# A change to a kernel

A Trainium2 kernel in Tile for eight cores. Each change is traced through the code before it is run; then its result is given, and at the end why.

## The inputs

From the reference program:

~~~python
D_MODEL = 1024
BATCH = 1
SEQ = 256
DEPTH = 1
DN_HEADS = 8
DN_HEAD_DIM = 128
DN_WIDTH = DN_HEADS * DN_HEAD_DIM
DN_CONV = 4
DN_CHUNK = 64
MOBA_HEADS = 8
MOBA_HEAD_DIM = 128
MOBA_WIDTH = MOBA_HEADS * MOBA_HEAD_DIM
MOBA_BLOCK = 256
MOBA_TOPK = 3
MOBA_QCHUNK = 16
REL_BUCKETS = 32
REL_MAX_DIST = 2048
N_BRANCH = 2
SPLITS = (3 * DN_WIDTH, DN_WIDTH, DN_HEADS, DN_HEADS, 3 * MOBA_WIDTH, MOBA_WIDTH, N_BRANCH * D_MODEL)
D_IN_PROJ = sum(SPLITS)
NORM_EPS = 1e-6
NEG_INF = -1e30
kernel_name = 'hybrid_deltanet_moba_block'
_drawn_inputs = setup_float32
def setup_float32(seed: int = 0) -> dict:
    key = jax.random.key(0)
    ks = jax.random.split(key, 12)
    f32 = jnp.float32
    x = jax.random.normal(ks[0], (BATCH, SEQ, D_MODEL), f32)
    norm_pre_w = 1.0 + 0.1 * jax.random.normal(ks[1], (D_MODEL,), f32)
    w_in = jax.random.normal(ks[2], (D_MODEL, D_IN_PROJ), f32) * D_MODEL ** -0.5
    b_gate = 0.1 * jax.random.normal(ks[3], (N_BRANCH * D_MODEL,), f32)
    conv_w = jax.random.normal(ks[4], (DN_CONV, 3 * DN_WIDTH), f32) * DN_CONV ** -0.5
    dn_a_log = jnp.log(jax.random.uniform(ks[5], (DN_HEADS,), f32, minval=1.0, maxval=16.0))
    dt = jnp.exp(jax.random.uniform(ks[6], (DN_HEADS,), f32, minval=math.log(1e-3), maxval=math.log(1e-1)))
    dn_dt_bias = dt + jnp.log(-jnp.expm1(-dt))
    dn_onorm_w = 1.0 + 0.1 * jax.random.normal(ks[7], (DN_HEAD_DIM,), f32)
    rel_bias = 0.5 * jax.random.normal(ks[8], (REL_BUCKETS, MOBA_HEADS), f32)
    w_branch = jax.random.normal(ks[9], (N_BRANCH, DN_WIDTH, D_MODEL), f32) * DN_WIDTH ** -0.5
    w_out = jax.random.normal(ks[10], (D_MODEL, D_MODEL), f32) * D_MODEL ** -0.5
    norm_post_w = 1.0 + 0.1 * jax.random.normal(ks[11], (D_MODEL,), f32)
    return {'x': x, 'norm_pre_w': norm_pre_w, 'w_in': w_in, 'b_gate': b_gate, 'conv_w': conv_w,
            'dn_a_log': dn_a_log, 'dn_dt_bias': dn_dt_bias, 'dn_onorm_w': dn_onorm_w,
            'rel_bias': rel_bias, 'w_branch': w_branch, 'w_out': w_out, 'norm_post_w': norm_post_w}
def setup_float32(seed=0):
    import zlib
    import numpy as np
    out = dict(_drawn_inputs(seed))
    spreads = {}
    factors = {}
    for name, (base, spread) in spreads.items():
        noise = np.random.default_rng([zlib.crc32(name.encode()), seed]).standard_normal(out[name].shape)
        drawn = base * np.exp(spread * noise) if base else spread * noise
        out[name] = __import__('jax').numpy.asarray(drawn.astype(out[name].dtype))
    for name, factor in factors.items():
        out[name] = (out[name] * factor).astype(out[name].dtype)
    return out
def setup_inputs():
    return {k: jnp.asarray(v).astype(jnp.bfloat16) for k, v in setup_float32(0).items()}
~~~

## The kernel

This version passes the check below.

~~~python
import math
import numpy as np
import ml_dtypes
from concourse import mybir, bass
from concourse.masks import make_identity
F32 = mybir.dt.float32
BF = mybir.dt.bfloat16
ALU = mybir.AluOpType
ACT = mybir.ActivationFunctionType
AX = mybir.AxisListType
SCALE = 128.0 ** -0.5
NEG = -1e30
def input_shard_spec():
    all8 = ("core_a", "core_b", "hbm")
    return {
        "rel_bias": (None, all8),
        "dn_a_log": (all8,),
        "dn_dt_bias": (all8,),
        "w_branch": (None, None, all8),
        "w_out": (None, all8),
        "norm_post_w": (all8,),
    }
def _consts():
    p = np.arange(128)[:, None]
    f = np.arange(128)[None, :]
    J = (p + f == 127).astype(np.float32)
    up = f > p
    m8 = up & (p // 8 == f // 8)
    m32 = up & (p // 32 == f // 32) & ~m8
    m128 = up & (p // 32 != f // 32)
    blocks = [("m8", -1.0 * m8), ("m32", -1.0 * m32), ("m128", -1.0 * m128), ("J", J)]
    off = {}
    o = 0
    for nme, b in blocks:
        off[nme] = o
        o += b.shape[1]
    main = np.concatenate([np.asarray(b, np.float32) for _, b in blocks], 1).astype(ml_dtypes.bfloat16)
    n = np.arange(384)
    dist = 255 - n
    d = np.maximum(dist, 1).astype(np.float32)
    large = 16 + (np.log(d / np.float32(16)) / np.float32(math.log(128.0)) * np.float32(16)).astype(np.int32)
    bkt = np.where(np.maximum(dist, 0) < 16, np.maximum(dist, 0), np.minimum(large, 31))
    E = np.zeros((33, 384), np.float32)
    for b in range(32):
        E[b] = ((bkt == b) & (dist >= 0))
    E[32] = np.where(dist < 0, NEG, 0.0)
    return main, off, E.astype(ml_dtypes.bfloat16)
def kernel(tc, ins, outs):
    nc = tc.nc
    x, w = ins["x"], ins["w_in"]
    cnp, off, enp = _consts()
    cd = nc.inline_tensor(cnp, name="cblk")
    cd = cd.ap() if hasattr(cd, "ap") else cd
    ed = nc.inline_tensor(enp, name="eblk")
    ed = ed.ap() if hasattr(ed, "ap") else ed
    EN = mybir.EngineType
    with tc.sbuf_pool(name="sb", bufs=1) as pool, tc.psum_pool(name="ps", bufs=1) as pp, \
            tc.manual_schedule(engines={EN.PE, EN.Activation, EN.DVE, EN.SP, EN.Pool}):
        cnt = [0]
        def sb(shape, dt=BF, name=None):
            cnt[0] += 1
            return pool.tile(shape, dt, name=name or f"t{cnt[0]}")
        def ps(tag, shape=(128, 512), dt=F32, bufs=None):
            cnt[0] += 1
            kw = {} if bufs is None else {"bufs": bufs}
            return pp.tile(list(shape), dt, name=f"p{cnt[0]}", tag=tag, **kw)
        def pj():
            return ps("pj", bufs=2)
        def ms_():
            return ps("m", bufs=2)
        V, A, P, T, S = nc.vector, nc.scalar, nc.gpsimd, nc.tensor, nc.sync
        def mm(out, lhsT, rhs, start=True, stop=True):
            T.matmul(out, lhsT=lhsT, rhs=rhs, start=start, stop=stop, skip_group_check=True)
        def f2(t_):
            return t_[:].rearrange("p a b -> p (a b)")
        xt = sb([128, 2, 1024])
        prm = sb([12, 128])
        prm2 = sb([3, 128])
        prn = sb([9, 128])
        wbd = sb([128, 8, 16])
        scb = sb([128, 2])
        rel = sb([33, 1])
        Ec = sb([33, 384])
        C = sb([128, cnp.shape[1]], BF, "C")
        for t in range(2):
            A.dma_start(out=xt[:, t, :], in_=x[0, 128 * t:128 * t + 128, :])
        A.dma_start(out=prn[0:8, :], in_=ins["norm_pre_w"].rearrange("(k p) -> k p", p=128))
        A.preload_act_table_set("natural_log_exp_and_others")
        pid = S.partition_id()
        def wslice(base):
            t_ = sb([128, 8, 128])
            S.dma_start(out=t_[:], in_=w[:, bass.ds(pid * 128 + base, 128)].rearrange("(k p) c -> p k c", p=128))
            return t_
        wk = wslice(1024)
        S.dma_start(out=wbd[:], in_=w[:, 4096:4112].rearrange("(k p) c -> p k c", p=128))
        S.dma_start(out=prm[0:12, :], in_=ins["conv_w"].rearrange("t (i c) -> (t i) c", i=3)[:, bass.ds(pid * 128, 128)])
        S.dma_start(out=scb[:, 1:2], in_=ins["dn_dt_bias"].rearrange("(o e) -> o e", o=1).broadcast_to([128, 1]))
        S.dma_start(out=scb[:, 0:1], in_=ins["dn_a_log"].rearrange("(o e) -> o e", o=1).broadcast_to([128, 1]))
        wq = wslice(0)
        S.dma_start(out=C[:], in_=cd[:, :])
        wv = wslice(2048)
        S.dma_start(out=rel[0:32, :], in_=ins["rel_bias"][:, :])
        S.dma_start(out=Ec[:], in_=ed[:, :])
        wqb = wslice(4112)
        wkb = wslice(5136)
        wvb = wslice(6160)
        row = sb([1, 384])
        hk = sb([128, 256])
        ra = row[:]
        def c(nme):
            return C[:, off[nme]:off[nme] + 128]
        wrm = sb([128, 256])
        V.memset(wrm[:], 0.0)
        idb_ = sb([128, 128])
        idb = idb_[:]
        V.memset(idb, 0.0)
        ones = sb([128, 128])
        V.memset(ones[:], 1.0)
        V.memset(rel[32:33, :], 1.0)
        epsc = sb([128, 1], F32)
        V.memset(epsc[:], 1e-6)
        NG = sb([128, 256])
        V.memset(NG[:], 0.0)
        vpid = V.partition_id()
        make_identity(nc, idb, nomemset=True)
        UU = sb([128, 3, 128])
        P.memset(f2(UU), 1.0)
        for i in (0, 2):
            P.affine_select(out=UU[:, i, :], in_=UU[:, i, :], compare_op=ALU.is_ge, fill=0.0, base=0, pattern=[[1, 128]], channel_multiplier=-1)
        P.affine_select(out=NG[:, 128:256], in_=NG[:, 128:256], compare_op=ALU.is_ge, fill=NEG, base=0, pattern=[[1, 128]], channel_multiplier=-1)
        phalf = sb([128, 2, 2], F32)
        P.memset(phalf[:, 0, :], 0.5)
        P.memset(phalf[:, 1, :], -0.5)
        eh = float(np.float32(ml_dtypes.bfloat16(1e-6)))
        epk = sb([128, 1])
        P.memset(epk[:], 0.0)
        P.memset(epk[0:2, :], 1e-6 - eh)
        P.memset(epk[0:1, :], eh)
        pads = []
        for i in range(3):
            pad = sb([128, 259])
            P.memset(pad[:, 0:3], 0.0)
            pads.append(pad)
        qpad, kpad, vpad = pads
        pw = ms_()
        def warm(n, cols=256):
            for i in range(n):
                mm(pw[:, 0:cols], wrm[:, 0:128], wrm[:, 0:cols])
        warm(11)
        ssq = sb([128, 2], F32)
        junk = sb([128, 1024])
        junk2 = sb([128, 1024])
        V.scalar_tensor_tensor(junk2[:], xt[:, 0, :], 1.0, xt[:, 0, :], op0=ALU.mult, op1=ALU.mult, accum_out=ssq[:, 0:1])
        A.activation(junk[:], xt[:, 1, :], ACT.Square, accum_out=ssq[:, 1:2])
        px = [ps("I%d" % h, (128, 2, 512), BF) for h in range(4)]
        def xtr(t):
            for k in range(8):
                T.transpose(px[k // 2][:, k % 2, 128 * t:128 * t + 128], xt[:, t, 128 * k:128 * k + 128], idb)
        pT = pj()
        pTb = pT[:].bitcast(BF)
        xtr(0)
        T.transpose(pTb[:, 0:8], prn[0:8, :], idb_[0:8, 0:8])
        xtr(1)
        npc = sb([128, 8], F32)
        V.tensor_copy(npc[:], pTb[:, 0:8])
        hT = sb([128, 8, 256])
        def hev(k, eng):
            if eng == "A":
                A.activation(hT[:, k, :], px[k // 2][:, k % 2, 0:256], ACT.Copy, scale=npc[:, k:k + 1])
            else:
                V.tensor_scalar(hT[:, k, :], px[k // 2][:, k % 2, 0:256], npc[:, k:k + 1], None, ALU.mult)
        lr = sb([128, 2], F32)
        r = sb([128, 2], F32)
        eac = sb([128, 2], F32)
        wsel = sb([128, 8, 2])
        dr = sb([128, 2, 128])
        wbv = wbd[:].rearrange("p k (w h) -> p k w h", w=2)
        A.activation(lr[:], ssq[:], ACT.Ln, scale=1.0 / 1024, bias=epsc[:])
        hev(4, "A")
        A.activation(r[:], lr[:], ACT.Exp, scale=-0.5)
        hev(6, "A")
        A.activation(dr[:, 1, :], idb, ACT.Copy, scale=r[:, 1:2])
        A.activation(eac[:], scb[:], ACT.Exp)
        for k in (0, 1, 2, 3, 5):
            hev(k, "V")
        V.tensor_scalar(wsel[:, :, 0:1], wbv[:, :, 0, bass.ds(vpid, 1)], -1.0, None, ALU.mult)
        V.tensor_copy(wsel[:, :, 1:2], wbv[:, :, 1, bass.ds(vpid, 1)])
        hev(7, "V")
        P.tensor_scalar(dr[:, 0, :], idb, r[:, 0:1], 1.0, ALU.mult, ALU.mult)
        pk = pj()
        pbd = ms_()
        prb = ps("I0")
        pTc = ps("I1", (128, 1024), BF)
        mm(pbd[:, 0:4], wrm[:, 0:128], wrm[:, 0:4], True, False)
        def bd(k, last=False):
            for t in range(2):
                mm(pbd[:, 2 * t:2 * t + 2], hT[:, k, 128 * t:128 * t + 128], wsel[:, k, :], False, last and t == 1)
        def pkm(k, first=False, last=False):
            mm(pk[:, 0:256], wk[:, k, :], hT[:, k, :], first, last)
        for k in (0, 1, 4, 2, 3):
            pkm(k, k == 0)
        T.transpose(pTc[:, 0:12], prm[0:12, :], idb_[0:12, 0:12])
        for k in (0, 1, 4, 2, 3, 5, 6, 7):
            bd(k, k == 7)
        for t in range(2):
            mm(prb[:, 128 * t:128 * t + 128], ones[:], dr[:, t, :])
        for k in (5, 6, 7):
            pkm(k, False, k == 7)
        GG0 = ps("I2")
        GG1 = ps("I3")
        mm(GG0[:, 0:128], idb, NG[:, 128:256], True, False)
        mm(GG1[:, 0:256], idb, NG[:, 0:256], True, False)
        pc = sb([128, 12], F32)
        V.tensor_scalar(pc[:], pTc[:, 0:12], 0.5, None, ALU.mult)
        dg = sb([128, 12, 128])
        def tap(i, j, eng):
            o_ = dg[:, 3 * j + i, :]
            s_ = pc[:, 3 * j + i:3 * j + i + 1]
            if eng is P:
                P.tensor_scalar(o_, idb, s_, 1.0, ALU.mult, ALU.mult)
            elif eng is V:
                V.tensor_scalar(o_, idb, s_, None, ALU.mult)
            else:
                A.activation(o_, idb, ACT.Copy, scale=s_)
        tap(1, 0, P)
        tap(1, 1, P)
        tap(1, 3, A)
        scf = sb([128, 1], F32)
        nea = sb([128, 1], F32)
        V.tensor_copy(scf[:], scb[:, 1:2])
        V.tensor_scalar(nea[:], eac[:, 0:1], -1.0, None, ALU.mult)
        zz = sb([128, 2, 2], F32)
        V.tensor_tensor(zz[:].rearrange("p w t -> p t w"), pbd[:, 0:4].rearrange("p (t w) -> p t w", t=2),
                        r[:].rearrange("p (t o) -> p t o", o=1).to_broadcast([128, 2, 2]), ALU.mult)
        ee = sb([128, 2, 2], F32)
        A.activation(f2(ee), f2(zz), ACT.Exp)
        rb = sb([128, 256], F32)
        A.copy(rb[:], prb[:, 0:256])
        rbb = sb([128, 256])
        el = sb([128, 2, 2], F32)
        nz = sb([128, 2], F32)
        V.tensor_scalar(el[:, 1, :], ee[:, 1, :], eac[:, 1:2], 1e18, ALU.mult, ALU.min)
        V.tensor_scalar(el[:, 0, :], ee[:, 0, :], 1e18, None, ALU.min)
        V.tensor_tensor(kpad[:, 3:259], pk[:, 0:256], rb[:], ALU.mult)
        V.tensor_scalar(nz[:], zz[:, 1, :], scf[:], nea[:], ALU.add, ALU.mult)
        tap(1, 2, V)
        lz = sb([128, 2, 2], F32)
        A.activation(f2(lz), f2(el), ACT.Ln, bias=1.0)
        A.preload_act_table_set("exp_and_others")
        hN = sb([128, 8, 256])
        for k in (7, 6, 5):
            P.tensor_tensor(hN[:, k, :], hT[:, k, :], rb[:], ALU.mult)
        def hn(k):
            V.tensor_tensor(hN[:, k, :], hT[:, k, :], rbb[:], ALU.mult)
        g = sb([128, 2], F32)
        ghl = sb([128, 2, 2])
        V.scalar_tensor_tensor(g[:], lz[:, 1, :], nea[:], nz[:], op0=ALU.mult, op1=ALU.min)
        V.scalar_tensor_tensor(ghl[:, 0, :], lz[:, 1, :], nea[:], nz[:], op0=ALU.mult, op1=ALU.min)
        lb = sb([128, 2], F32)
        V.tensor_tensor(lb[:], lz[:, 0, :], zz[:, 0, :], ALU.max)
        V.tensor_tensor(ghl[:, 1, :], g[:], ghl[:, 0, :], ALU.subtract)
        V.tensor_copy(rbb[:], rb[:])
        hn(0)
        def projmm(p_, wt, h_, ks=range(8), first=0, last=7):
            for k in ks:
                mm(p_[:, 0:256], wt[:, k, :], h_[:, k, :], k == first, k == last)
        def convmm(p_, pad, i):
            for tap_ in range(4):
                mm(p_[:, 256:512], dg[:, 3 * tap_ + i, :], pad[:, tap_:tap_ + 256], tap_ == 0, tap_ == 3)
        pq = pj()
        projmm(pq, wq, hT, range(0, 5))
        convmm(pk, kpad, 1)
        gb = lambda a, t: ghl[:, a, t:t + 1].to_broadcast([128, 128])
        pgc = ms_()
        projmm(pq, wq, hT, range(5, 6))
        for t in range(2):
            for a in range(2):
                mm(pgc[:, t:t + 1], UU[:, 0, :], ghl[:, a, t:t + 1], a == 0, a == 1)
        for a in range(2):
            mm(GG0[:, 0:128], gb(a, 0), UU[:, 0, :], False, a == 1)
        for a in range(2):
            mm(GG1[:, 128:256], gb(a, 1), UU[:, 2, :], False, False)
            mm(GG1[:, 0:128], gb(a, 0), ones[:], False, False)
            mm(GG1[:, 0:128], gb(a, 1), UU[:, 2, :], False, a == 1)
        projmm(pq, wq, hT, range(6, 8))
        ngc = sb([128, 2], F32)
        V.scalar_tensor_tensor(ngc[:], pgc[:, 0:2], -1.0, lb[:], op0=ALU.mult, op1=ALU.subtract)
        th = sb([128, 256], F32)
        A.activation(th[:], pk[:, 256:512], ACT.Tanh)
        D = sb([128, 384])
        A.activation(D[:, 0:128], GG0[:, 0:128], ACT.Exp, bias=ngc[:, 0:1])
        A.activation(D[:, 256:384], GG1[:, 128:256], ACT.Exp, bias=ngc[:, 1:2])
        A.activation(D[:, 128:256], GG1[:, 0:128], ACT.Exp, bias=ngc[:, 0:1])
        D8 = sb([128, 2, 128])
        P.tensor_tensor(D8[:, 0, :], D[:, 0:128], c("m8"), ALU.mult)
        P.tensor_tensor(D8[:, 1, :], D[:, 256:384], c("m8"), ALU.mult)
        P.tensor_tensor(hN[:, 4, :], hT[:, 4, :], rb[:], ALU.mult)
        kT = sb([128, 256])
        V.scalar_tensor_tensor(kT[:], th[:], 1.0, pk[:, 256:512], op0=ALU.add, op1=ALU.mult)
        hn(1)
        ksq = sb([128, 256])
        V.tensor_tensor(ksq[:], kT[:], kT[:], ALU.mult)
        hn(2)
        hn(3)
        pS = ps("I1")
        pv = ps("I0")
        po_ = (7, 0, 6, 1, 5, 2, 3, 4)
        mm(pS[:, 0:128], kT[:, 0:128], kT[:, 0:128])
        mm(pS[:, 256:384], kT[:, 128:256], kT[:, 128:256])
        mm(pS[:, 128:256], kT[:, 0:128], kT[:, 128:256])
        projmm(pv, wv, hN, po_[0:1], 7, 4)
        pss = ms_()
        for t in range(2):
            mm(pss[:, t:t + 1], ones[:], epk[:], True, False)
            mm(pss[:, t:t + 1], ksq[:, 128 * t:128 * t + 128], ones[:, 0:1], False, True)
        prow = ms_()
        mm(prow[0:1, 0:384], rel[:], Ec[:, 0:384])
        A.copy(row[:], prow[0:1, 0:384])
        projmm(pv, wv, hN, po_[1:8], 7, 4)
        wzb = wslice(7184)
        S.dma_start(out=hk[:], in_=bass.AP(tensor=ra.tensor, offset=ra.offset, ap=[[ra.ap[0][0], 1], [1, 128], [1, 256]]))
        S.dma_start(out=prm2[0:1, :], in_=ins["dn_onorm_w"].rearrange("(o e) -> o e", o=1))
        S.dma_start(out=prm2[1:3, :], in_=ins["b_gate"].rearrange("(i c) -> i c", i=2)[:, bass.ds(pid * 128, 128)])
        wza = wslice(3072)
        wg1 = wslice(9232)
        wg0 = wslice(8208)
        def kload(t_, ap):
            S.dma_start(out=t_[:], in_=ap.rearrange("(k p) c -> p k c", p=128))
            return t_
        wb1 = kload(sb([128, 8, 128]), ins["w_branch"][1])
        wb0 = kload(sb([128, 8, 128]), ins["w_branch"][0])
        wo = kload(sb([128, 8, 128]), ins["w_out"])
        wpb = sb([128, 128])
        S.dma_start(out=wpb[:], in_=ins["norm_post_w"].rearrange("(o e) -> o e", o=1).broadcast_to([128, 128]))
        cd_ = sb([128, 2], F32)
        cj = sb([128, 2], F32)
        V.reciprocal(cj[:], pss[:, 0:2])
        NT = sb([128, 384])
        blk = [0, 256]
        QQ = sb([128, 2, 2, 128])
        M32 = [sb([128, 128]) for _ in range(2)]
        M128 = [sb([128, 128]) for _ in range(2)]
        X1T = [sb([128, 128]) for _ in range(2)]
        for ch in range(2):
            V.scalar_tensor_tensor(QQ[:, ch, 1, :], pS[:, blk[ch]:blk[ch] + 128], cj[:, ch:ch + 1], D8[:, ch, :], op0=ALU.mult, op1=ALU.mult)
            P.tensor_tensor(X1T[ch][:], QQ[:, ch, 1, :], idb, ALU.add)
        for ch in range(2):
            V.transpose(QQ[:, ch, 0, :], QQ[:, ch, 1, :])
        V.tensor_copy(cd_[:], pss[:, 0:2])
        A.copy(vpad[:, 3:259], pv[:, 0:256])
        Sc = sb([128, 384])
        A.activation(Sc[:, 0:256], pS[:, 0:256], ACT.Copy, scale=cj[:, 0:1])
        A.activation(Sc[:, 256:384], pS[:, 256:384], ACT.Copy, scale=cj[:, 1:2])
        kn = sb([128, 2], F32)
        cv = [sb([128, 256], F32) for _ in range(4)]
        def masks():
            V.tensor_tensor(NT[:], Sc[:], D[:], ALU.mult)
            for ch in range(2):
                P.tensor_tensor(M32[ch][:], NT[:, blk[ch]:blk[ch] + 128], c("m32"), ALU.mult)
            for j in (2, 3):
                P.tensor_scalar(cv[j][:], vpad[:, j:j + 256], pc[:, 3 * j + 2:3 * j + 3], 1.0, ALU.mult, ALU.mult)
            P.tensor_tensor(cv[2][:], cv[2][:], cv[3][:], ALU.add)
        def m128(ch):
            P.tensor_tensor(M128[ch][:], NT[:, blk[ch]:blk[ch] + 128], c("m128"), ALU.mult)
        yb = sb([128, 2, 128])
        vs = sb([128, 2, 128])
        N21 = sb([128, 128])
        AT = sb([128, 384])
        qss = sb([128, 2], F32)
        qsr = sb([128, 2], F32)
        zsa = sb([128, 256], F32)
        gt = [sb([128, 256], F32) for _ in range(2)]
        pc2 = sb([128, 3], F32)
        pobl, zbl = [], []
        def filler():
            pqb = ms_()
            projmm(pqb, wqb, hN, range(0, 2))
            yield
            masks()
            V.tensor_tensor(qpad[:, 3:259], pq[:, 0:256], rb[:], ALU.mult)
            projmm(pqb, wqb, hN, range(2, 7))
            qbT = sb([128, 256])
            yield
            projmm(pqb, wqb, hN, range(7, 8))
            A.activation(qbT[:], pqb[:, 0:256], ACT.Copy, scale=SCALE)
            for j in (0, 1, 3):
                tap(0, j, V)
            pkb = ms_()
            projmm(pkb, wkb, hN, range(0, 4))
            yield
            projmm(pkb, wkb, hN, range(4, 8))
            V.tensor_scalar(cv[0][:], vpad[:, 0:256], pc[:, 2:3], None, ALU.mult)
            kbT = sb([128, 256])
            tap(0, 2, A)
            A.copy(kbT[:], pkb[:, 0:256])
            yield
            V.scalar_tensor_tensor(cv[1][:], vpad[:, 1:257], pc[:, 5:6], cv[0][:], op0=ALU.mult, op1=ALU.add)
            m128(0)
            P.tensor_tensor(cv[3][:], cv[1][:], cv[2][:], ALU.add)
            m128(1)
            P.tensor_tensor(kn[:], cd_[:], phalf[:, 0, :], ALU.pow)
            convmm(pq, qpad, 0)
            thq = sb([128, 256], F32)
            A.activation(thq[:], pq[:, 256:512], ACT.Tanh)
            yield
            qT = sb([128, 256])
            V.scalar_tensor_tensor(qT[:], thq[:], 1.0, pq[:, 256:512], op0=ALU.add, op1=ALU.mult)
            qsq = sb([128, 256])
            P.tensor_tensor(qsq[:], qT[:], qT[:], ALU.mult)
            psc = ms_()
            mm(psc[:, 0:128], c("J"), hk[:, 128:256], True, False)
            mm(psc[:, 0:128], qbT[:, 0:128], kbT[:, 0:128], False, True)
            mm(psc[:, 128:384], c("J"), hk[:], True, False)
            mm(psc[:, 128:384], qbT[:, 128:256], kbT[:], False, True)
            yield
            nmx = [sb([128, 1], F32) for _ in range(2)]
            V.reduce_max(nmx[0][:], psc[:, 0:128], axis=AX.X, negate=True)
            V.reduce_max(nmx[1][:], psc[:, 128:384], axis=AX.X, negate=True)
            thv = sb([128, 256], F32)
            A.activation(thv[:], cv[3][:], ACT.Tanh)
            sm = sb([128, 2], F32)
            Pm = sb([128, 384])
            A.activation(Pm[:, 0:128], psc[:, 0:128], ACT.Exp, bias=nmx[0][:], accum_out=sm[:, 0:1])
            pvb = pj()
            def vbmm(t, ks=range(8)):
                for k in ks:
                    mm(pvb[:, 128 * t:128 * t + 128], hN[:, k, 128 * t:128 * t + 128], wvb[:, k, :], k == 0, k == 7)
            vbmm(0)
            yield
            vT = sb([128, 256])
            V.scalar_tensor_tensor(vT[:], thv[:], 1.0, cv[3][:], op0=ALU.add, op1=ALU.mult)
            A.activation(Pm[:, 128:384], psc[:, 128:384], ACT.Exp, bias=nmx[1][:], accum_out=sm[:, 1:2])
            pA = ms_()
            mm(pA[:, 0:256], kT[:, 0:128], qT[:])
            mm(pA[:, 256:384], kT[:, 128:256], qT[:, 128:256])
            pvt = ps("pj", (128, 1024), BF, bufs=2)
            T.transpose(pvt[:, 256:384], NT[:, 128:256], idb)
            T.transpose(pvt[:, 384:387], prm2[0:3, :], idb_[0:3, 0:3])
            V.tensor_copy(N21[:], pvt[:, 256:384])
            V.scalar_tensor_tensor(AT[:, 0:256], pA[:, 0:256], cj[:, 0:1], D[:, 0:256], op0=ALU.mult, op1=ALU.mult)
            vbmm(1, range(0, 3))
            yield
            for t in range(2):
                T.transpose(pvt[:, 128 * t:128 * t + 128], vT[:, 128 * t:128 * t + 128], idb)
            vbmm(1, range(3, 6))
            for t in range(2):
                mm(pA[:, 384 + t:385 + t], qsq[:, 128 * t:128 * t + 128], ones[:, 0:1])
            V.tensor_scalar(qss[:], pA[:, 384:386], 128 * 128e-6, 128 * 128e-12, ALU.mult, ALU.add)
            P.tensor_tensor(qsr[:], qss[:], phalf[:, 0, :], ALU.pow)
            for t in range(2):
                A.activation(vs[:, t, :], pvt[:, 128 * t:128 * t + 128], ACT.Copy, scale=kn[:, t:t + 1])
            yield
            rsm = sb([128, 2], F32)
            V.reciprocal(rsm[:], sm[:])
            dsm = sb([128, 2, 128])
            for t in range(2):
                P.tensor_scalar(dsm[:, t, :], idb, rsm[:, t:t + 1], 1.0, ALU.mult, ALU.mult)
            vbmm(1, range(6, 8))
            vb = sb([128, 2, 128])
            A.copy(f2(vb), pvb[:, 0:256])
            pza = ms_()
            projmm(pza, wza, hN, range(0, 3))
            yield
            projmm(pza, wza, hN, range(3, 6))
            yield
            V.scalar_tensor_tensor(AT[:, 256:384], pA[:, 256:384], cj[:, 1:2], D[:, 256:384], op0=ALU.mult, op1=ALU.mult)
            projmm(pza, wza, hN, range(6, 8))
            thza = sb([128, 256], F32)
            pPT = ms_()
            yield
            A.activation(thza[:], pza[:, 0:256], ACT.Tanh, scale=0.5)
            yield
            PT = sb([128, 384])
            pzb = pj()
            projmm(pzb, wzb, hN, range(0, 1))
            yield
            projmm(pzb, wzb, hN, range(1, 7))
            V.tensor_scalar(pc2[:, 0:1], pvt[:, 384:385], 0.5 * 128.0 ** 0.5, None, ALU.mult)
            V.tensor_scalar(pc2[:, 1:3], pvt[:, 385:387], 0.5, None, ALU.mult)
            def zs(t):
                sl = slice(128 * t, 128 * t + 128)
                V.scalar_tensor_tensor(zsa[:, sl], thza[:, sl], 1.0, pza[:, sl], op0=ALU.add, op1=ALU.mult)
            zs(0)
            yield
            zs(1)
            yield
            projmm(pzb, wzb, hN, range(7, 8))
            thzb = sb([128, 256], F32)
            A.activation(thzb[:], pzb[:, 0:256], ACT.Tanh, scale=0.5)
            mm(pPT[:, 0:128], Pm[:, 0:128], dsm[:, 0, :])
            mm(pPT[:, 128:256], Pm[:, 128:256], dsm[:, 1, :])
            mm(pPT[:, 256:384], Pm[:, 256:384], dsm[:, 1, :])
            A.copy(PT[:], pPT[:, 0:384])
            pg = [ps("I1"), ms_()]
            projmm(pg[0], wg0, hN, range(0, 2))
            yield
            projmm(pg[0], wg0, hN, range(2, 4))
            pob = pj()
            pobl.append(pob)
            mm(pob[:, 0:256], vb[:, 0, :], PT[:, 0:256], True, False)
            mm(pob[:, 128:256], vb[:, 1, :], PT[:, 256:384], False, True)
            zb2 = sb([128, 256], F32)
            V.scalar_tensor_tensor(zb2[:], thzb[:], 1.0, pzb[:, 0:256], op0=ALU.add, op1=ALU.mult)
            zbl.append(zb2)
            projmm(pg[0], wg0, hN, range(4, 8))
            A.activation(gt[0][:], pg[0][:, 0:256], ACT.Tanh, scale=0.5, bias=pc2[:, 1:2])
            projmm(pg[1], wg1, hN)
            A.activation(gt[1][:], pg[1][:, 0:256], ACT.Tanh, scale=0.5, bias=pc2[:, 2:3])
            A.preload_act_table_set("natural_log_exp_and_others")
            yield
        def ybmul(t):
            V.scalar_tensor_tensor(yb[:, t, :], pobl[0][:, 128 * t:128 * t + 128], 0.5, zbl[0][:, 128 * t:128 * t + 128], op0=ALU.mult, op1=ALU.mult)
        fgen = filler()
        def fill():
            next(fgen, None)
        fill()
        yb_all = [sb([128, 8, 128]) for _ in range(2)]
        ya_all = [sb([128, 8, 128]) for _ in range(2)]
        m_all = [sb([128, 8, 128]) for _ in range(2)]
        s_all = [sb([128, 8, 2], F32) for _ in range(2)]
        fin_all = [sb([128, 8, 128]) for _ in range(2)]
        fo = sb([128, 2, 1024])
        mg = [sb([128, 128]) for _ in range(2)]
        m1 = [sb([128, 128], F32) for _ in range(2)]
        m0 = [sb([128, 128], F32) for _ in range(2)]
        fss = [sb([128, 2], F32) for _ in range(2)]
        ow = [sb([128, 128]) for _ in range(2)]
        REP = "R p f -> S p R f"
        coll = tc.collective(replica_groups=[list(range(8))],
                           shared_outs=[a_[:] for l_ in (yb_all, ya_all, m_all, s_all, fin_all) for a_ in l_], sems=10)
        cc = coll.__enter__()
        sem = list(cc.sems)
        def bcast(i, dst, src):
            return (sem[i], cc.remote_dma_broadcast_einops(dst[:], src, remote_sem=sem[i], repeat=REP), dst)
        def land(h_):
            cc.wait_inc(h_[0], h_[1], acquire=[h_[2][:]])
        def pair(ch, bank, L0, R0, L1, R1, out):
            p_ = ps("I%d" % (bank + ch))
            mm(p_[:, 0:128], L0, R0)
            mm(p_[:, 128:256], L1, R1)
            if ch == 0:
                V.tensor_copy(f2(out), p_[:, 0:256])
            else:
                A.copy(f2(out), p_[:, 0:256])
        def ystep(XT, Wm, WT, YT, B):
            py = [ps("I%d" % ch) for ch in range(2)]
            for ch in range(2):
                mm(py[ch][:, 0:128], idb, XT[ch], True, False)
            for ch in range(2):
                mm(py[ch][:, 0:128], Wm[ch], XT[ch], False, True)
                pb_ = ps("I%d" % (2 + ch))
                mm(pb_[:, 0:128], WT[ch], Wm[ch])
                A.copy(YT[ch][:], py[ch][:, 0:128])
                V.tensor_tensor(B[ch][:], pb_[:, 0:128], idb, ALU.add)
        two = range(2)
        t128 = lambda: [sb([128, 128]) for _ in two]
        t256 = lambda: [sb([128, 2, 128]) for _ in two]
        Q2 = t256()
        for ch in two:
            pair(ch, 2, QQ[:, ch, 1, :], QQ[:, ch, 0, :], QQ[:, ch, 0, :], QQ[:, ch, 1, :], Q2[ch])
        fill()
        YT, B = t128(), t128()
        ystep([X1T[ch][:] for ch in two], [Q2[ch][:, 0, :] for ch in two], [Q2[ch][:, 1, :] for ch in two], YT, B)
        fill()
        Xc = t256()
        for ch in two:
            pair(ch, 0, YT[ch][:], B[ch][:], B[ch][:], YT[ch][:], Xc[ch])
        fill()
        for lv, MT in enumerate((M32, M128)):
            W = t256()
            for ch in two:
                pair(ch, 2, MT[ch][:], Xc[ch][:, 0, :], Xc[ch][:, 0, :], MT[ch][:], W[ch])
            fill()
            YT, B = t128(), t128()
            ystep([Xc[ch][:, 1, :] for ch in two], [W[ch][:, 0, :] for ch in two], [W[ch][:, 1, :] for ch in two], YT, B)
            fill()
            if lv == 0:
                Xc = t256()
                for ch in two:
                    pair(ch, 0, YT[ch][:], B[ch][:], B[ch][:], YT[ch][:], Xc[ch])
            else:
                TT = t128()
                for ch in two:
                    p_ = ps("I%d" % ch)
                    mm(p_[:, 0:128], B[ch][:], YT[ch][:])
                    V.tensor_copy(TT[ch][:], p_[:, 0:128])
            fill()
        pu = ps("I2")
        mm(pu[:, 0:128], TT[0][:], vs[:, 0, :])
        pK = ps("I3")
        mm(pK[:, 0:128], N21[:], TT[1][:])
        po = [ps("I1")]
        V.tensor_copy(po[0][:, 128:129], qsr[:, 0:1])
        u1 = sb([128, 128])
        V.tensor_copy(u1[:], pu[:, 0:128])
        KT = sb([128, 128])
        A.activation(KT[:], pK[:, 0:128], ACT.Copy, scale=-1.0)
        fill()
        pu2 = ps("I0")
        po.append(ps("I2"))
        mm(pu2[:, 0:128], TT[1][:], vs[:, 1, :], True, False)
        mm(po[0][:, 0:128], AT[:, 0:128], u1[:])
        mm(pu2[:, 0:128], KT[:], u1[:], False, True)
        fill()
        V.tensor_copy(po[1][:, 128:129], qsr[:, 1:2])
        u2 = sb([128, 128])
        V.tensor_copy(u2[:], pu2[:, 0:128])
        ob_ = sb([128, 2, 128])
        oss = sb([128, 2], F32)
        ojk = sb([128, 129])
        fjk = sb([128, 4, 64])
        orr = sb([128, 2], F32)
        dor = sb([128, 2, 128])
        ya = [sb([128, 128]) for _ in range(2)]
        pya = [ps("I0"), ps("I3")]
        def o_sq(t):
            A.activation(ojk[:], po[t][:, 0:129], ACT.Square, accum_out=oss[:, t:t + 1])
            P.tensor_tensor(orr[:, t:t + 1], oss[:, t:t + 1], phalf[:, 1, 0:1], ALU.pow)
            if t == 0:
                fill()
            A.copy(ob_[:, t, :], po[t][:, 0:128])
        def o_d(t):
            V.tensor_scalar(dor[:, t, :], idb, orr[:, t:t + 1], None, ALU.mult)
            mm(pya[t][:, 0:128], ob_[:, t, :], dor[:, t, :])
        def o_y(t):
            V.scalar_tensor_tensor(ya[t][:], pya[t][:, 0:128], pc2[:, 0:1], zsa[:, 128 * t:128 * t + 128], op0=ALU.mult, op1=ALU.mult)
        o_sq(0)
        fill()
        mm(po[1][:, 0:128], AT[:, 128:256], u1[:], True, False)
        mm(po[1][:, 0:128], AT[:, 256:384], u2[:], False, True)
        o_sq(1)
        fill()
        o_d(0)
        fill()
        o_y(0)
        ha = [bcast(0, ya_all[0], ya[0][:])]
        fill()
        o_d(1)
        fill()
        o_y(1)
        ha.append(bcast(2, ya_all[1], ya[1][:]))
        hb = []
        for t in range(2):
            ybmul(t)
            hb.append(bcast(1 + 2 * t, yb_all[t], yb[:, t, :]))
        hm = [None, None]
        for t in range(2):
            land(ha[t])
            pa = ms_() if t == 0 else ps("I2")
            for k in range(8):
                mm(pa[:, 0:128], wb0[:, k, :], ya_all[t][:, k, :], k == 0, k == 7)
            V.scalar_tensor_tensor(m0[t][:], gt[0][:, 128 * t:128 * t + 128], 1.0, pa[:, 0:128], op0=ALU.add, op1=ALU.mult)
        for t in range(2):
            land(hb[t])
            pb = ps("I%d" % t)
            for k in range(8):
                mm(pb[:, 0:128], wb1[:, k, :], yb_all[t][:, k, :], k == 0, k == 7)
            V.scalar_tensor_tensor(m1[t][:], gt[1][:, 128 * t:128 * t + 128], 1.0, pb[:, 0:128], op0=ALU.add, op1=ALU.mult)
            V.tensor_tensor(mg[t][:], m0[t][:], m1[t][:], ALU.add)
            hm[t] = bcast(4 + t, m_all[t], mg[t][:])
        hs_ = [None, None]
        hf = [None, None]
        for t in range(2):
            land(hm[t])
            pout = [ps("I%d" % (2 * t + h)) for h in range(2)]
            for h in range(2):
                sl = slice(64 * h, 64 * h + 64)
                for k in range(8):
                    mm(pout[h][:, 0:64], m_all[t][:, k, :], wo[:, k, sl], k == 0, k == 7)
                A.activation(fjk[:, 2 * t + h, :], pout[h][:, 0:64], ACT.Square, scale=0.5, accum_out=fss[t][:, h:h + 1])
                V.scalar_tensor_tensor(ow[t][:, sl], pout[h][:, 0:64], 0.5, wpb[:, sl], op0=ALU.mult, op1=ALU.mult)
            hs_[t] = bcast(6 + t, s_all[t], fss[t][:])
            hf[t] = bcast(8 + t, fin_all[t], ow[t][:])
        a0, b0, a1 = 512, 768, 512
        fr = []
        def fscale(t):
            land(hs_[t])
            fsum = sb([128, 1], F32)
            V.reduce_sum(fsum[:], s_all[t][:].rearrange("p r h -> p (r h)"), axis=AX.X)
            fl = sb([128, 1], F32)
            A.activation(fl[:], fsum[:], ACT.Ln, scale=1.0 / 1024, bias=epsc[:])
            fr.append(sb([128, 1], F32))
            A.activation(fr[t][:], fl[:], ACT.Exp, scale=-0.5)
        o2 = [fin_all[t][:].rearrange("p r e -> p (r e)") for t in range(2)]
        def fstt(t, lo, hi):
            V.scalar_tensor_tensor(fo[:, t, lo:hi], o2[t][:, lo:hi], fr[t][:], xt[:, t, lo:hi], op0=ALU.mult, op1=ALU.add)
        def fact(t, lo, eng):
            os_ = sb([128, 1024 - lo])
            A.activation(os_[:], o2[t][:, lo:1024], ACT.Copy, scale=fr[t][:])
            return lambda: eng.tensor_tensor(fo[:, t, lo:1024], os_[:], xt[:, t, lo:1024], ALU.add)
        fscale(0)
        land(hf[0])
        fact(0, b0, P)()
        fscale(1)
        fstt(0, 0, a0)
        fstt(0, a0, b0)
        land(hf[1])
        v1 = fact(1, a1, V)
        fstt(1, 0, a1)
        v1()
        coll.__exit__(None, None, None)
        for q_, t, lo, hi in ((S, 0, 0, a0), (S, 0, a0, b0), (A, 0, b0, 1024), (S, 1, 0, a1), (S, 1, a1, 1024)):
            q_.dma_start(out=outs[0][0][128 * t:128 * t + 128, lo:hi], in_=fo[:, t, lo:hi])
~~~

## The check

Each version is built for the chip and then run in the instruction-level simulator with its race detector on. The run must end, and the outputs must be finite and agree with the reference within bounds. A version can fail by a data race, a semaphore race, a deadlock, NaN or inf, wrong values, a read of memory that it has not written, or a refusal by the build. The simulator fills memory that was never written with NaN and refuses most reads of bytes that still belong to an earlier tile. Tile gives a tile its slot at its first write; tiles of one tag take their slots in the order in which the code first writes them, while other ready work may be reordered; a deadlock over slots is found when the kernel is built.

## Change 1, to the kernel above

~~~diff
--- before.py
+++ after.py
@@ -97,8 +97,8 @@
         S.dma_start(out=scb[:, 1:2], in_=ins["dn_dt_bias"].rearrange("(o e) -> o e", o=1).broadcast_to([128, 1]))
         S.dma_start(out=scb[:, 0:1], in_=ins["dn_a_log"].rearrange("(o e) -> o e", o=1).broadcast_to([128, 1]))
         wq = wslice(0)
+        wv = wslice(2048)
         S.dma_start(out=C[:], in_=cd[:, :])
-        wv = wslice(2048)
         S.dma_start(out=rel[0:32, :], in_=ins["rel_bias"][:, :])
         S.dma_start(out=Ec[:], in_=ed[:, :])
         wqb = wslice(4112)
@@ -304,11 +304,11 @@
         hn(3)
         pS = ps("I1")
         pv = ps("I0")
-        po_ = (7, 0, 6, 1, 5, 2, 3, 4)
+        projmm(pv, wv, hT, range(0, 2))
         mm(pS[:, 0:128], kT[:, 0:128], kT[:, 0:128])
         mm(pS[:, 256:384], kT[:, 128:256], kT[:, 128:256])
         mm(pS[:, 128:256], kT[:, 0:128], kT[:, 128:256])
-        projmm(pv, wv, hN, po_[0:1], 7, 4)
+        projmm(pv, wv, hT, range(2, 3))
         pss = ms_()
         for t in range(2):
             mm(pss[:, t:t + 1], ones[:], epk[:], True, False)
@@ -316,7 +316,7 @@
         prow = ms_()
         mm(prow[0:1, 0:384], rel[:], Ec[:, 0:384])
         A.copy(row[:], prow[0:1, 0:384])
-        projmm(pv, wv, hN, po_[1:8], 7, 4)
+        projmm(pv, wv, hT, range(3, 8))
         wzb = wslice(7184)
         S.dma_start(out=hk[:], in_=bass.AP(tensor=ra.tensor, offset=ra.offset, ap=[[ra.ap[0][0], 1], [1, 128], [1, 256]]))
         S.dma_start(out=prm2[0:1, :], in_=ins["dn_onorm_w"].rearrange("(o e) -> o e", o=1))
@@ -347,7 +347,7 @@
         for ch in range(2):
             V.transpose(QQ[:, ch, 0, :], QQ[:, ch, 1, :])
         V.tensor_copy(cd_[:], pss[:, 0:2])
-        A.copy(vpad[:, 3:259], pv[:, 0:256])
+        V.tensor_tensor(vpad[:, 3:259], pv[:, 0:256], rb[:], ALU.mult)
         Sc = sb([128, 384])
         A.activation(Sc[:, 0:256], pS[:, 0:256], ACT.Copy, scale=cj[:, 0:1])
         A.activation(Sc[:, 256:384], pS[:, 256:384], ACT.Copy, scale=cj[:, 1:2])
@@ -377,7 +377,6 @@
             projmm(pqb, wqb, hN, range(0, 2))
             yield
             masks()
-            V.tensor_tensor(qpad[:, 3:259], pq[:, 0:256], rb[:], ALU.mult)
             projmm(pqb, wqb, hN, range(2, 7))
             qbT = sb([128, 256])
             yield
@@ -388,6 +387,7 @@
             pkb = ms_()
             projmm(pkb, wkb, hN, range(0, 4))
             yield
+            V.tensor_tensor(qpad[:, 3:259], pq[:, 0:256], rb[:], ALU.mult)
             projmm(pkb, wkb, hN, range(4, 8))
             V.tensor_scalar(cv[0][:], vpad[:, 0:256], pc[:, 2:3], None, ALU.mult)
             kbT = sb([128, 256])
~~~

### Trace

1. Hunks in order.
   - `wv = wslice(2048)` moves ahead of the `C` load on the SP queue.
   - `po_` goes. The first two `pv` matmuls (bank tag `I0`) now precede the `pS` group (tag `I1`) and read `hT` instead of `hN`.
   - The single `po_[0:1]` matmul becomes `range(2, 3)` on `hT`.
   - The seven remaining matmuls become `range(3, 8)` on `hT`.
   - The `vpad` evacuation changes from `A.copy` to a Vector multiply by `rb`.
   - The `qpad` multiply leaves the second filler segment and enters the fourth, ahead of `cv[0]`.

2. Load order. `wslice` allocates its own tile under a counted name; `C` is named explicitly and allocated earlier. Does either load wait on a compute result? Neither names one, and the first SP load that does is `hk`, which reads `row` and is issued after both. `C` is read by `D8` on Pool and later by `c("J")`; dependency tracking orders those reads after the DMA. The swap only changes arrival times.

3. Accumulation of `pv`. `projmm` defaults to `first=0, last=7`. The calls cover k = 0, 1; then 2; then 3..7. Start is set only at k = 0, stop only at k = 7, and all eight indices appear once. Between the parts, PE writes `pS` in `I1`, `pss` and `prow` under `m`. Does one of their start flags clear the written bits of `pv`? The Trainium skill's PSUM page limits the clearing to the bank holding the output, and two live PSUM tiles do not share a bank. So `pv` keeps its partial sum through the interruptions.

4. Slot of `I0`. Tiles in order: `px[0]`, `prb`, `pv`, then `py` of `ystep`. The last read of `prb` is `A.copy(rb[:], prb[:, 0:256])`. PE reaches `pv` after `convmm(pk, kpad, 1)`, which needs `kpad`, which needs `rb`. The release therefore precedes the earlier first write without a cycle. `pS` follows `pTc` in `I1`, whose read into `pc` also feeds the taps used by that convolution.

5. Meaning of `hT` in place of `hN`. The product is wv^T times hT, shape 128 channels by 256 tokens. `hN` was `hT` times the per-token norm, spread over partitions in `rb`. That norm lies on the free axis, so it factors out of the sum over k, and `pv * rb` restores it. `rb` is F32 [128, 256], filled by the ones-matmul against the diagonals `dr`. The key and query paths use the same form: `kpad` is `pk * rb`, `qpad` is `pq * rb`. No second scaling follows, since `cv` reads `vpad` directly. Rounding changes in the bfloat16 placement.

6. Legality of the new `V.tensor_tensor`. Inputs are `pv` in PSUM and `rb` in SBUF; output is bfloat16 in SBUF at columns 3..258 of 259. Only one tensor input is in PSUM, as the Trainium skill's PSUM page requires. Columns 0..2 come from the Pool memset. Both shapes are [128, 256].

7. Could Vector stall in a cycle there? It waits for `pv` k = 7. PE's preceding work needs `rel`, `Ec`, `kT`, `ksq`, `epk`, `hT`, `wv`; none depends on a later Vector instruction. `prow` takes the `m` slot of `pgc`, read by `ngc` earlier on Vector. `pqb` takes an `m` slot that `pss` or `prow` has released, and the last read of `pss`, `V.tensor_copy(cd_[:], pss[:, 0:2])`, stands just before the multiply. Pool reads `vpad` in `masks()`, traced later. ScalarE still reads `pS` for `Sc`, in another bank. No circular wait appears.

8. Move of `qpad`. Segment 1 begins `pqb`; segment 2 runs `masks()`; segment 3 sets taps 0, 1, 3; segment 4 writes `qpad`; segment 5 issues `convmm(pq, qpad, 0)`. Does the reader still follow the writer? The `yield` ending segment 4 lies between them, so yes. `pq` occupies `pj` slot 0; the next claimant there is `pvt`, first written in segment 8, after `thq` and `qT` read `pq`. `pvb` takes the slot of `pk`. The convolution's start flag on columns 256..511 comes after columns 0..255 have been read through the `qpad` dependency.

9. Leftovers. `po_` has no remaining use; `po` and `pout` are other names. `hN` is still produced for k = 0..7 and consumed by `pqb` and later projections. No SBUF tile is added, and no collective semaphore is touched.

10. Weighing: no fault was found. The riskiest new access is the Vector read of `pv` scaled by `rb`; it closes on `projmm(pv, wv, hT, range(3, 8))` finishing the group before it and on the token axis of `rb` matching that of `pv`. The forecast is a pass.

Verdict before the run: it passes the check (chance of passing: 95 in 100).

### Result

The version passed the check.

## Why change 1 passed

A near version deadlocked:

~~~text
concourse.bass_interp.DeadlockException: Deadlock detected!
Tile p143_483 (needed by I-485, InstMatmult from kernel.py::73) is waiting for a slot of tag 'I0' of pool 'ps' (bufs=1); all of that tag's slots are held by p75_358.
If the tiles on a line above must be live at the same time, raise bufs= for their tag or give some of them another tag.
Core 0, ins I-486, InstMatmult from kernel.py::73 deadlocked waiting for instruction I-485, InstMatmult from kernel.py::73 to start in instruction I-486
Core 0, ins I-487, InstMatmult from kernel.py::73 deadlocked waiting for instruction I-485, InstMatmult from kernel.py::73 to start in instruction I-487
[cut]
~~~

From that version to this one:

~~~diff
--- before.py
+++ after.py
@@ -348,4 +348,5 @@
             V.transpose(QQ[:, ch, 0, :], QQ[:, ch, 1, :])
         V.tensor_copy(cd_[:], pss[:, 0:2])
+        V.tensor_tensor(vpad[:, 3:259], pv[:, 0:256], rb[:], ALU.mult)
         Sc = sb([128, 384])
         A.activation(Sc[:, 0:256], pS[:, 0:256], ACT.Copy, scale=cj[:, 0:1])
@@ -357,4 +358,7 @@
             for ch in range(2):
                 P.tensor_tensor(M32[ch][:], NT[:, blk[ch]:blk[ch] + 128], c("m32"), ALU.mult)
+            for j in (2, 3):
+                P.tensor_scalar(cv[j][:], vpad[:, j:j + 256], pc[:, 3 * j + 2:3 * j + 3], 1.0, ALU.mult, ALU.mult)
+            P.tensor_tensor(cv[2][:], cv[2][:], cv[3][:], ALU.add)
         def m128(ch):
             P.tensor_tensor(M128[ch][:], NT[:, blk[ch]:blk[ch] + 128], c("m128"), ALU.mult)
@@ -377,12 +381,8 @@
             qbT = sb([128, 256])
             yield
-            V.tensor_tensor(vpad[:, 3:259], pv[:, 0:256], rb[:], ALU.mult)
             projmm(pqb, wqb, hN, range(7, 8))
             A.activation(qbT[:], pqb[:, 0:256], ACT.Copy, scale=SCALE)
             for j in (0, 1, 3):
                 tap(0, j, V)
-            for j in (2, 3):
-                P.tensor_scalar(cv[j][:], vpad[:, j:j + 256], pc[:, 3 * j + 2:3 * j + 3], 1.0, ALU.mult, ALU.mult)
-            P.tensor_tensor(cv[2][:], cv[2][:], cv[3][:], ALU.add)
             pkb = ms_()
             projmm(pkb, wkb, hN, range(0, 4))
~~~

The riskiest point is when bank `I0` is released. `pv` holds the only slot of that tag, and the next tile there is `py[0]` in `ystep`, first written by PE with `mm(py[ch][:, 0:128], idb, XT[ch], True, False)`. Before that write, `pv` must have had its last read, `V.tensor_tensor(vpad[:, 3:259], pv[:, 0:256], rb[:], ALU.mult)`. Here that read stands right after `V.tensor_copy(cd_[:], pss[:, 0:2])`, ahead of the first `fill()` and of `ystep`.

The near version had it in the filler's third segment, which runs at the `fill()` after the first `ystep`. `manual_schedule` lists PE and DVE. On Vector the read therefore followed `V.tensor_tensor(B[ch][:], pb_[:, 0:128], idb, ALU.add)`. That add needs the `pb_` matmul, which follows the `py` matmul on PE, which waits for `pv`: a cycle.

The message fits: `p143_483` waits for `I0`, held by `p75_358`, and I-486 and I-487 wait behind I-485. The tile numbers count the calls of `sb` and `ps`, and counting them in the order in which the code runs gives `py[0]` for `p143` and `pv` for `p75`. The deciding rule, which the message fits: a slot is free only after its holder's last use, here the read of `pv`. The build stopped, so no program reached a chip.

The trace in hindsight. The forecast was right, but the trace only partly reached the real risk. Step 4 listed "then `py` of `ystep`" as the next `I0` tile and then checked only how `pv` obtains the slot from `prb`. Step 7 tested work that precedes the Vector multiply, not the `py` write after it. Step 10 named the `pv` read but closed it on values and the token axis rather than on its place before `ystep`. Step 7 put off Pool's `vpad` reads in `masks()`, and no later step traced them; the code closes this, since `masks()` runs in segment 2, after the multiply. The result settles that no slot cycle remains and that `pv * rb` agrees with the reference within the bounds.

To carry over. When the last read of a single-buffered PSUM tile moves or changes engine, find the next tile of that tag and check that the read precedes, on its own engine's queue, every instruction that depends on that tile's first write. Expand generator segments into the order in which `fill()` emits them.
